# A change to a kernel

A Trainium2 kernel in raw Bass. Each change is traced through the code before it is run; then its result is given, and at the end why.

## The inputs

From the reference program:

~~~python
D_MODEL = 1024
BATCH = 1
SEQ = 256
DEPTH = 2
GRID_W = 64
NA_HEADS = 8
NA_HEAD_DIM = 64
NA_WIDTH = NA_HEADS * NA_HEAD_DIM
NA_WIN_ROWS = 8
NA_WIN_COLS = 16
NA_COL_BLOCK = NA_WIN_COLS
NA_KEY_COL_BLOCK = 2 * NA_WIN_COLS
DIFF_HEADS = 4
DIFF_HEAD_DIM = 64
DIFF_QK_WIDTH = DIFF_HEADS * 2 * DIFF_HEAD_DIM
DIFF_V_WIDTH = DIFF_HEADS * 2 * DIFF_HEAD_DIM
MLA_HEADS = 8
MLA_NOPE_DIM = 64
MLA_ROPE_DIM = 32
MLA_V_DIM = 64
MLA_Q_RANK = 384
MLA_KV_RANK = 256
MLA_WIDTH = MLA_HEADS * MLA_V_DIM
N_BRANCH = 3
BRANCH_WIDTH = 512
D_IN = 3 * NA_WIDTH + 2 * DIFF_QK_WIDTH + DIFF_V_WIDTH + MLA_Q_RANK + MLA_KV_RANK + MLA_ROPE_DIM + N_BRANCH * D_MODEL
D_FF = -(-8 * D_MODEL // (3 * 256)) * 256
ROPE_THETA = 500000.0
DIFF_ROT_DIM = DIFF_HEAD_DIM // 4
Q_BLOCK = 128
DN_ALPHA = (2 * DEPTH) ** 0.25
DN_BETA = (8 * DEPTH) ** -0.25
LN_EPS = 1e-5
RMS_EPS = 1e-6
CHUNK = 128
N_HEADS = 8
N_KV_HEADS = 2
HEAD_DIM = 64
GQA_GROUP = N_HEADS // N_KV_HEADS
SG_HEADS = 8
CONV_W = 3
def setup_inputs(seed=0):
    out = dict(first_inputs(seed))
    for name, value in second_inputs(seed + 1).items():
        if name != "x":
            out[name + "_2"] = value
    return out
def setup_inputs(seed=0):
    import zlib
    import numpy as np
    out = dict(_drawn_inputs(seed))
    spreads = {}
    factors = {'b_gate': 8.0,
     'na_rpb': 8.0,
     'diff_subln_g': 8.0,
     'mla_q_norm_g': 8.0,
     'mla_kv_norm_g': 8.0,
     'w_mla_qb': 3.157,
     'k_norm_g_2': 2.686,
     'sg_norm_g_2': 3.865,
     'conv_b_2': 3.826}
    for name, (base, spread) in spreads.items():
        noise = np.random.default_rng([zlib.crc32(name.encode()), seed]).standard_normal(out[name].shape)
        drawn = base * np.exp(spread * noise) if base else spread * noise
        out[name] = __import__('jax').numpy.asarray(drawn.astype(out[name].dtype))
    for name, factor in factors.items():
        out[name] = (out[name] * factor).astype(out[name].dtype)
    return out
~~~

## The kernel

This version passes the check below. Parts that the changes do not touch are left out, as marked.

~~~python
from contextlib import ExitStack
from collections import defaultdict, namedtuple
from itertools import chain
import math
import concourse.bass as bass
from concourse import mybir
F32 = mybir.dt.float32
F32R = mybir.dt.float32r
BF16 = mybir.dt.bfloat16
ALU = mybir.AluOpType
ACT = mybir.ActivationFunctionType
AX = mybir.AxisListType
P = 128
S = 256
D = 1024
DEPTH = 2
RING = 3
SPLIT = 4
# ... lines 19 to 23 left out
MLA_Q, MLA_KV, MLA_R = 384, 256, 32
MLA_COL = NA_W + DIFF_W
PROJ = MLA_COL + MLA_Q + MLA_KV + MLA_R
D_IN = PROJ + 3 * D
U2, VV2, O2 = 768, 1280, 1792
ALPHA = (2 * DEPTH) ** 0.25
LN_EPS, RMS_EPS = 1e-5, 1e-6
C = NA_W
WINDOWS = (0, 8, 24, 32)
SBUF = (
    ("raw", [P, RING, PIECE], F32), ("whi", [P, SPLIT, PIECE], F32R), ("wlo", [P, SPLIT, PIECE], F32R),
    ("x", [P, 2, D], F32), ("xT", [P, 8, 2, S], F32R),
    ("aTh", [P, 4, S], F32R), ("aTl", [P, 4, S], F32R), ("bTh", [P, 5, S], F32R), ("bTl", [P, 5, S], F32R),
# ... lines 37 to 43 stand in the diff
SEMS = (
    "raw0", "raw1", "raw2",
    "w_hi", "w_lo", "w_used",
    "th0_sum",
# ... lines 48 to 53 left out
    "x_sq", "x_root", "qk_sq", "qk_root", "vv_sq", "vv_root", "out_sq", "out_root",
    "turned", "turn_hi", "turn_lo",
    "gate_tanh", "merged",
    "first_sum", "windows_in", "rotated", "subln", "lam", "lam_exp",
    "qk_turned", "qk_out", "scored", "negm", "exped", "heads_out",
# ... lines 59 to 65 stand in the diff
Kernel = namedtuple("Kernel", "nc t out m s raws free size first after call bank halves seen")
class Count(defaultdict):
    def __init__(self):
        super().__init__(int)
    def up(self, name, n=1):
        self[name] += n
        return self[name]
# ... lines 73 to 83 left out
    for L in range(DEPTH):
# ... lines 85 to 98 left out
    for L in range(DEPTH):
# ... lines 100 to 110 left out
    first, after, call, size = {}, {}, {}, []
# ... lines 112 to 116 left out
        ps = ctx.enter_context(nc.psum_tensor("ps", [P, 8, 512], F32))
# ... lines 118 to 130 left out
def sync_program(k):
    SP, t, m, s = k.nc.sync, k.t, k.m, k.s
    n = Count()
    def load_piece(src, kts, width, src2=None):
        i = n["piece"]
        slot = i % RING
        dst = m.raw[:, slot, 0:kts * width].rearrange("p (k w) -> p k w", k=kts)
# ... lines 138 to 145 left out
        if i >= RING:
            SP.wait_ge(s.w_lo, i - RING + 1)
        for d, a in parts:
            SP.dma_start(d, a).then_inc(k.raws[slot], 16)
        n.up("piece")
    def load_ffn(b, w_in, w_out, L):
# ... lines 152 to 161 left out
        for c in range(b, NSTEP):
            load_up(c)
            load_down(c - b)
        for c in range(NSTEP - b, NSTEP):
# ... lines 166 to 171 stand in the diff
            SP.dma_start(dst, src).then_inc(s.par, 16)
    def out_of_psum(name):
        for th in range(2):
            bank, nth = k.bank[name, th]
            SP.wait_ge(k.free[bank], nth)
    SP.dma_start(m.x[:, 0, :], t["x"][0, 0:P, :]).then_inc(s.x_in, 16)
    for dst, src in ((m.ident[:], t["ident"]), (m.rope[:], t["rope"].rearrange("(h p) c -> p h c", p=P))):
        SP.dma_start(dst, src).then_inc(s.par, 16)
    for L in range(DEPTH):
        w1 = t["w_in"][L].rearrange("(k p) n -> p k n", p=P)
        def load_cols(c0, width):
# ... lines 183 to 191 left out
        if not L:
            SP.dma_start(m.x[:, 1, :], t["x"][0, P:S, :]).then_inc(s.x_in2, 16)
# ... lines 194 to 213 left out
        SP.dma_start(m.vec[:, 0:D], t["b_gate"][L:L + 1, 2 * D:3 * D].broadcast_to([P, D])).then_inc(s.gate_b2, 16)
# ... lines 215 to 223 left out
        SP.dma_start(m.vec[:, 0:D], t["ln1_g"][L:L + 1, :].broadcast_to([P, D])).then_inc(s.ln_in, 16)
        SP.dma_start(m.vec[:, D:2 * D], t["ln1_b"][L:L + 1, :].broadcast_to([P, D])).then_inc(s.ln_in, 16)
        if L + 1 == DEPTH:
            SP.wait_ge(s.merged, 4 * DEPTH)
            load_parameters(0)
        load_ffn(2, t["w_ffn_in"], t["w_ffn_out"], L)
        SP.wait_ge(s.normed, 8 * L + 8)
        SP.dma_start(m.vec[:, 0:D], t["ln_g"][L + 1:L + 2, :].broadcast_to([P, D])).then_inc(s.vec, 16)
        SP.dma_start(m.vec[:, D:2 * D], t["ln_b"][L + 1:L + 2, :].broadcast_to([P, D])).then_inc(s.vec, 16)
    for L in range(DEPTH):
        w2 = t["w_in_2"][L].rearrange("(k p) n -> p k n", p=P)
        for c0 in (0, 512, VV2, U2):
            if c0 == 512:
                load_piece(w2[:, :, c0:c0 + 256], 8, 256)
# ... lines 238 to 246 stand in the diff
            load_parameters(L + 1)
    for th in range(2):
        for n4 in range(2):
            o = slice(n4 * 512, n4 * 512 + 512)
            SP.wait_ge(s.normed, 8 * DEPTH + 4 * DEPTH + 2 * th + n4 + 1)
            SP.dma_start(k.out[0].rearrange("(h p) c -> p h c", p=P)[:, th, o], m.x[:, th, o]).then_inc(s.stored, 16)
    SP.wait_ge(s.stored, 64)
def pool_program(k):
    PO, t, m, s = k.nc.gpsimd, k.t, k.m, k.s
    n = Count()
    def rsqrt(sem, dst, hv, mul, eps, out=None):
        PO.wait_ge(sem, n.up(sem.name))
        PO.tensor_scalar(dst, dst, mul, eps, ALU.mult, ALU.add).then_inc(s.pool_step, 1)
        PO.wait_ge(s.pool_step, n.up("step"))
        PO.tensor_tensor(dst, dst, hv, ALU.pow).then_inc(out or s.rstd, 1)
    def rsqrt_moment(th):
        PO.wait_ge(s.moments, n.up("moments"))
        dst = m.small[:, th:th + 1]
        PO.tensor_scalar(dst, m.mv[:, th, 1:2], 1.0, LN_EPS, ALU.mult, ALU.add).then_inc(s.pool_step, 1)
        PO.wait_ge(s.pool_step, n.up("step"))
# ... lines 267 to 272 stand in the diff
    def load_bias(L):
        PO.dma_start(m.rpb[:, :, :, 0:P], t["rpb"][L]).then_inc(s.lay, 16)
    def rope_tables(L):
        PO.wait_ge(s.par, 32 + 48 * (L + 1))
        if L:
            PO.wait_ge(s.rotated, 2 * DEPTH + 2 * L)
        else:
            PO.dma_start(m.cw, t["conv"][0]).then_inc(s.conv_w, 16)
        for i in range(2):
            gain = m.brow[:, i * 64:i * 64 + 64].rearrange("p (a z d) -> p a z d", a=2, z=2)
            for j in range(2):
                for th in range(2):
                    angle = m.rope[:, th, 48 + 32 * j:80 + 32 * j].rearrange("p (a d) -> p a d", a=2)
                    c0 = D + 768 + i * 128 + j * 64
                    o = PO.tensor_tensor(m.gate[:, th, c0:c0 + 64].rearrange("p (a z d) -> p a z d", a=2, z=2),
                                         spread(angle, [P, 2, 2, 16], 2), gain, ALU.mult)
        o.then_inc(s.tables, 1)
    load_bias(0)
    for L in range(DEPTH):
        PO.dma_start(m.pcol[:, 0:6], t["pcol1"][L]).then_inc(s.lay, 16)
        PO.dma_start(m.lamc[:], t["lamc"][L:L + 1, :].broadcast_to([P, 2])).then_inc(s.lay, 16)
        PO.dma_start(m.gate[:, 0, 0:256], t["lam"][L:L + 1, :].broadcast_to([P, 256])).then_inc(s.lay, 16)
        PO.wait_ge(s.lay, 64 * (L + 1))
        PO.wait_ge(s.normed, 8 * L + 4)
        PO.dma_start(m.vec[:], t["b_gate"][L:L + 1, 0:2 * D].broadcast_to([P, 2 * D])).then_inc(s.gate_b, 16)
# ... lines 298 to 300 left out
        if L + 1 < DEPTH:
            PO.wait_ge(s.negm, 24 * L + 8)
# ... lines 303 to 310 left out
    for L in range(DEPTH):
        if L:
            rope_tables(L)
            rsqrt(s.x_sq, *rows(0, 1), 1.0 / D, RMS_EPS, out=s.x_root)
        rsqrt(s.x_sq, *rows(1, 1), 1.0 / D, RMS_EPS, out=s.x_root)
        rsqrt(s.qk_sq, *rows(52, 4), 1.0 / 64, RMS_EPS, out=s.qk_root)
# ... lines 317 to 322 stand in the diff
        if L + 1 < DEPTH:
            PO.wait_ge(s.conv_sum, 2 * NSTEP * (L + 1))
            PO.dma_start(m.cw, t["conv"][L + 1]).then_inc(s.conv_w, 16)
def tensor_program(k):
    PE, m, s = k.nc.tensor, k.m, k.s
    ps = m.ps
    n = Count()
    def gemm(name, kts, outs, width, stat, first=True, last=True, toff=0, ths=(0, 1), parts=None, before=None):
        i0 = k.first[name]
        views = []
        for i, c in enumerate(kts):
# ... lines 334 to 336 left out
        for th in ths:
            kt = 0
            for i, c in enumerate(kts):
# ... lines 340 to 343 left out
                if th == 0:
                    PE.wait_ge(s.w_lo, i0 + i + 1)
# ... lines 346 to 362 left out
    def by_features(name, before, first, joined=True):
        i0 = k.first[name]
        for pair in range(2):
            for kt in range(8):
                slot, j, end = (i0 + kt // 4) % SPLIT, kt % 4, kt == 7
# ... lines 368 to 398 left out
        bank = ps[:, 4 + 2 * th + n4, :].rearrange("p (k s) -> p k s", k=4)
        for kt in range(4):
# ... lines 401 to 403 left out
    def turn_x(th, n4, ready=None):
# ... lines 405 to 411 left out
        if kt in (0, 4):
# ... lines 413 to 421 left out
    def half(name, th, kts, width, stat, toff=0, before=None):
        i0, b = k.first[name], next_bank(name, th)
        o, kt = ps[:, b, 0:width], 0
# ... lines 425 to 446 left out
    def chunk(name, kts, width, stat, toff=0, before=None):
# ... lines 448 to 451 left out
        for th in range(2):
            bank, nth = k.bank[name, th]
            PE.wait_ge(k.free[bank], nth)
    def filler(stage, steps, share):
        def fill(*point, rest=False):
            taken = 0
            while rest or taken < share:
                width = next(steps, None)
                if width is None:
                    break
                taken += width
            mark(stage + point)
# ... lines 464 to 475 left out
        for th in range(2):
# ... lines 477 to 482 left out
    def score_windows(g0, h0, g):
# ... lines 484 to 486 left out
        for w, k0 in enumerate(WINDOWS):
            half, b = w // 2, w % 2
# ... lines 489 to 499 left out
        for half in range(2):
# ... lines 501 to 518 left out
        for kt in range(2):
# ... lines 520 to 526 left out
        for kt in range(2):
# ... lines 528 to 547 left out
        k.bank[name, th] = (b, used[b])
# ... lines 549 to 554 left out
    for L in range(DEPTH):
        def cols(*name):
            return chunk((1, L, *name), (4, 4), 512, xT)
        def branch(i, j, stat, before=None):
# ... lines 559 to 568 left out
        for i, (j, th, before) in enumerate(((0, 0, x_ready), (1, 0, x_ready_turn), (0, 1, x_ready), (1, 1, None))):
# ... lines 570 to 572 left out
        g0, h0 = n.up("groups", 4) - 4, n.up("heads", 8) - 8
        p0, m0 = n.up("probs", 8) - 8, n.up("pairs", 4) - 4
        steps = chain(cols("n", 2), cols("d", 0), cols("d", 1), chunk((1, L, "lq"), (4, 4), MLA_Q, xT),
                      chunk((1, L, "lkv"), (4, 4), MLA_KV + MLA_R, xT), cols("d", 2))
        fill = filler((1, L, "na"), steps, 2200)
# ... lines 578 to 599 left out
        fill(5, 0, rest=True)
        g0, h0 = n.up("groups", 4) - 4, n.up("heads", 8) - 8
        m_na, p0, y0 = m0, n.up("probs", 4) - 4, 4 * L
        PE.wait_ge(s.rotated, 2 * L + 1)
        turn_pair(g0, 0, C, C + 512)
        for i, width in enumerate(cols("g", 0, 0)):
# ... lines 606 to 627 left out
        fill = filler((1, L, "df"), chain(*steps), 1500)
# ... lines 629 to 654 left out
        fill(5, 0, rest=True)
        g0, h0 = n.up("groups", 8) - 8, n.up("heads", 8) - 8
        p0, m0 = n.up("probs", 8) - 8, n.up("pairs", 4) - 4
# ... lines 658 to 665 left out
        for i, width in enumerate(cols("g", 1, 0)):
# ... lines 667 to 680 left out
        fill = filler((1, L, "ml"), chain(*steps), 1500)
# ... lines 682 to 705 left out
        fill(5, 0, rest=True)
# ... lines 707 to 711 left out
        for width in branch(2, 0, aT, half_done):
# ... lines 713 to 723 left out
        for width in branch(2, 1, aT, half_way):
# ... lines 725 to 740 left out
        for i, (j, th, before) in enumerate(((0, 0, merged_ready), (1, 0, None), (0, 1, merged_ready), (1, 1, w_turn))):
# ... lines 742 to 752 left out
        def up(c, ths=(0, 1), parts=None, before=None):
            gemm((1, L, "up", c), (4, 4), wide((0, 1), 2 * FC), 2 * FC, xT, ths=ths, parts=parts, before=before)
# ... lines 755 to 769 left out
        up(0, before=up_turn)
# ... lines 771 to 796 left out
    for L in range(DEPTH):
# ... lines 798 to 801 left out
        for i, (name, kts, width, th, before) in enumerate((("q", (4, 4), 512, 0, x_ready), ("k", (8,), 256, 0, x_ready_turn),
                                                            ("q", (4, 4), 512, 1, x_ready), ("k", (8,), 256, 1, None))):
# ... lines 804 to 807 left out
        g0, h0 = n.up("groups", 4) - 4, n.up("heads", 8) - 8
        p0, m0 = n.up("probs", 8) - 8, n.up("pairs", 4) - 4
# ... lines 810 to 819 left out
        for th in range(2):
            mm = PE.transpose(ps[:, 6, S + th * P:S + (th + 1) * P], m.proj[:, th, 512:640], m.ident[:])
        mm.then_inc(s.qk_turned, 1)
        def sg_mix(gh):
            b = next_bank((2, L, "m", gh), 0)
            PE.wait_ge(s.sg_in, L + 1)
# ... lines 826 to 828 left out
            mm.then_inc(s.sg_mixed, 1)
            k.halves.append(((2, L, "m", gh), 0))
            yield 1200
        def sg_turn(gh):
# ... lines 833 to 835 left out
            for kt in (2 * gh, 2 * gh + 1):
                for th in range(2):
                    mm = PE.transpose(ps[:, b, (kt % 2) * S + th * P:(kt % 2) * S + (th + 1) * P],
                                      m.proj[:, th, VV2 + kt * P:VV2 + (kt + 1) * P], m.ident[:])
# ... lines 840 to 842 left out
        def sg_ready(th, kt):
            if th == 0 and kt in (0, 2):
                bank, nth = k.bank[(2, L, "t", kt // 2), 0]
# ... lines 846 to 859 stand in the diff
                for th in range(2):
# ... lines 861 to 873 stand in the diff
                for th in range(2):
                    for j in range(2):
                        rows = slice(64 * j, 64 * j + 64)
                        mm = PE.matmul(ps[:, 3 + j, th * S:(th + 1) * S], m.qk[rows, g % 2, th * P:(th + 1) * P],
                                       m.qk[rows, 0, S:2 * S], start=True, stop=True)
                        if th:
# ... lines 880 to 911 stand in the diff
        for i, (j, th, before) in enumerate(((0, 0, outputs_ready), (1, 0, None), (0, 1, out_turn), (1, 1, None))):
            for _ in half((2, L, "a", j), th, (4,), 512, aT, before=before):
                pass
            mark((2, L, "a", i))
        def conv_turn():
            PE.wait_ge(s.conv_up, 2 * NSTEP * L + 2)
            turned = ps[:, 4:6, :].rearrange("p b (f s) -> p (b f) s", f=2)
            for f in range(4):
                for th in range(2):
                    mm = PE.transpose(turned[:, f, th * P:(th + 1) * P],
                                      m.proj[:, 0, th * 512 + f * P:th * 512 + (f + 1) * P], m.ident[:])
# ... lines 923 to 930 left out
        def up(c, before=None):
            gemm((2, L, "up", c), (4, 4), wide((0, 1), 2 * FC), 2 * FC, xT, before=before)
        def up_features(c):
            def ready(pair, kt):
                if kt == 0 and c == 1 and pair:
                    PE.wait_ge(s.conv_up, 2 * NSTEP * L + 2)
# ... lines 937 to 943 left out
        def down(c, th, before=None):
# ... lines 945 to 968 left out
        up(0, before=up_turn)
# ... lines 970 to 974 left out
        for th in range(2):
# ... lines 976 to 980 left out
def scalar_program(k):
    AC, t, m, s = k.nc.scalar, k.t, k.m, k.s
    ps = m.ps
    n = Count()
    def split_to(pieces):
        while n["split"] < min(pieces, len(k.size)):
            i = n.up("split") - 1
            slot, w = i % RING, k.size[i]
            AC.wait_ge(k.raws[slot], 32 * (i // RING + 1))
            if i >= SPLIT:
                AC.wait_ge(s.w_used, i - SPLIT + 1)
            AC.activation(m.whi[:, i % SPLIT, 0:w], m.raw[:, slot, 0:w], ACT.Copy).then_inc(s.w_hi, 1)
    def split(times=1):
        split_to(n["split"] + times)
    def turn_hi_quarter(th, n4, scale=1.0):
        AC.wait_ge(s.turned, n.up("turned"))
        AC.activation(m.xTh[:, 4 * n4:4 * n4 + 4, th * P:(th + 1) * P],
                      ps[:, 4 + 2 * th + n4, :].rearrange("p (k s) -> p k s", k=4), ACT.Copy,
                      scale=scale).then_inc(s.turn_hi, 1)
# ... lines 1000 to 1002 left out
    def turn_hi_gains(th, n4, col):
        AC.wait_ge(s.turned, n.up("turned"))
        for kt in range(4):
            a = AC.activation(m.xTh[:, 4 * n4 + kt, th * P:(th + 1) * P], ps[:, 4 + 2 * th + n4, kt * P:(kt + 1) * P], ACT.Copy,
                              scale=m.pcol[:, col + 4 * n4 + kt:col + 4 * n4 + kt + 1])
# ... lines 1008 to 1013 left out
    def evict(name, th):
        L, kind = name[1:3]
        bank, nth = k.bank[name, th]
        o, free = ps[:, bank, :], k.free[bank]
        root = m.small[:, th:th + 1]
        if kind in ("q", "k") and name[0] == 2:
            wait_sum(name, th)
            AC.wait_ge(s.x_root, 4 * L + th + 1)
            if kind == "q":
                dst, src = [v.rearrange("p (j g d) -> p j g d", j=2, g=4) for v in (m.gate[:, th, 0:512], o)]
                AC.activation(m.proj[:, th, 0:512].rearrange("p (g j d) -> p j g d", j=2, g=4), src, ACT.Copy, scale=root)
            else:
                dst, src = m.gate[:, th, 512:640], o[:, 0:P]
# ... lines 1027 to 1035 left out
        if kind == "u" and th:
            for half in range(2):
                bank, nth = k.bank[name, half]
                wait_sum(name, half)
                AC.activation(m.proj[:, half, U2:U2 + 512], ps[:, bank, :], ACT.Gelu_apprx_tanh,
                              scale=m.small[:, half:half + 1]).then_inc(k.free[bank], 1)
        if kind == "t":
            AC.wait_ge(s.turned, n.up("turned"))
            for i in range(2):
                kt = 2 * name[3] + i
                AC.activation(m.bTh[:, kt, :], o[:, i * S:(i + 1) * S], ACT.Copy,
                              scale=m.pcol[:, 4 + kt:5 + kt]).then_inc(s.turn_hi, 1)
        if kind in ("n", "d"):
            c0 = name[3] * 512 + (C if kind == "d" else 0)
            wait_sum(name, th)
            scale = 0.125 if name[2:] == ("n", 0) else 1.0
            AC.activation(m.proj[:, th, c0:c0 + 512], o, ACT.Copy, scale=scale).then_inc(free, 1)
        if kind in ("lq", "lkv"):
            c0, width, rank, col = (MLA_COL, MLA_Q, MLA_Q, 24) if kind == "lq" else (MLA_COL + MLA_Q, MLA_KV + MLA_R, MLA_KV, 26)
# ... lines 1055 to 1066 left out
        if kind == "kv":
            c0 = 768 + name[3] * 384
# ... lines 1069 to 1071 left out
    def catch(*point, ahead=SPLIT):
        pieces, halves = k.seen[point]
        ended = k.halves[n["halves"]:halves]
        n["halves"] = halves
        for name, th in ended:
            if name[2] != "g":
                evict(name, th)
        split_to(pieces + ahead)
        for name, th in ended:
            if name[2] == "g":
                evict(name, th)
    def exp_pair(h0, p_free, g, scale, biased=False):
        for h in (2 * g, 2 * g + 1):
# ... lines 1085 to 1087 left out
            for th in range(2):
                dst = m.prob[:, h % 4, th, 0:P if biased else S]
                src = dst if biased else ps[:, 3 + h % 2, th * S:(th + 1) * S]
                e = AC.activation(dst, src, ACT.Exp, bias=m.negm[:, h % 4, 1, th:th + 1], scale=scale,
                                  accum_out=m.rs[:, h, th:th + 1])
            e.then_inc(s.exped, 1)
    def probs_out(p0, i, m_free, width=2 * S):
        AC.wait_ge(s.probs_turned, p0 + i + 1)
        if m_free > 0:
            AC.wait_ge(s.pairs_mixed, m_free)
        AC.activation(m.probT[:, i % 2, 0:width], ps[:, 5, 0:width], ACT.Copy).then_inc(s.probs_out, 1)
    def pair_hi(m0, g):
        AC.wait_ge(s.pairs_mixed, m0 + g + 1)
        AC.activation(m.aTh[:, g, :], ps[:, 7, (g % 2) * S:(g % 2 + 1) * S], ACT.Copy).then_inc(s.pair_hi, 1)
# ... lines 1102 to 1112 stand in the diff
            bank = ps[:, bank0 + b, :].rearrange("p (k s) -> p k s", k=2)
            AC.wait_ge(s.turned, n.up("turned"))
            if gain is None:
                AC.activation(dst[:, koff + 2 * b:koff + 2 * b + len(kts), :], bank[:, 0:len(kts), :],
                              ACT.Copy).then_inc(s.turn_hi, 1)
            else:
                for kt in kts:
                    AC.activation(dst[:, koff + kt, :], bank[:, kt % 2, :], ACT.Copy, scale=gain(kt)).then_inc(s.turn_hi, 1)
    def out_squares(col, c0):
        for th in range(2):
            q = AC.activation(m.gate[:, th, 1152:1664], m.proj[:, th, c0:c0 + 512], ACT.Square,
                              accum_out=m.small[:, col + th:col + th + 1])
        q.then_inc(s.out_sq, 1)
    def x_squares(th, col):
        AC.activation(m.gate[:, th, 0:D], m.x[:, th, :], ACT.Square, accum_out=m.small[:, col + th:col + th + 1]).then_inc(s.x_sq, 1)
    AC.dma_start(m.vec[:, 0:D], t["ln_g"][0:1, :].broadcast_to([P, D])).then_inc(s.vec, 16)
    AC.dma_start(m.vec[:, D:2 * D], t["ln_b"][0:1, :].broadcast_to([P, D])).then_inc(s.vec, 16)
    AC.wait_ge(s.init, 1)
    AC.activation(m.small[:, 60:61], m.half[:, 0:1], ACT.Exp)
    for L in range(DEPTH):
# ... lines 1133 to 1141 left out
        h0, p0, m0 = n.up("heads", 8) - 8, n.up("probs", 8) - 8, n.up("pairs", 4) - 4
        catch(1, L, "na", 0, 0, ahead=SPLIT - 1)
        for g in range(5):
# ... lines 1145 to 1147 left out
            if g == 0:
                AC.wait_ge(s.lam, L + 1)
                AC.activation(m.small[:, 6:8], m.small[:, 4:6], ACT.Exp).then_inc(s.lam_exp, 1)
# ... lines 1151 to 1164 left out
        h0, p0 = n.up("heads", 8) - 8, n.up("probs", 4) - 4
        catch(1, L, "df", 0, 0)
        for g in range(5):
# ... lines 1168 to 1175 left out
            if g:
                AC.wait_ge(s.heads_mixed, n.up("diff"))
                for th in range(2):
                    o, ri = ps[:, 7, ((g - 1) % 2 * 2 + th) * P:((g - 1) % 2 * 2 + th + 1) * P], m.ri[:, 2 * g - 2, th:th + 1]
# ... lines 1180 to 1190 left out
        h0, p0, m0 = n.up("heads", 8) - 8, n.up("probs", 8) - 8, n.up("pairs", 4) - 4
# ... lines 1192 to 1283 left out
    for L in range(DEPTH):
# ... lines 1285 to 1294 left out
        catch(2, L, "q", "half")
        catch(2, L, "q", 2, ahead=SPLIT - 1)
        catch(2, L, "q", 3, ahead=SPLIT - 2)
        for i, ahead in ((4, SPLIT), (9, 0), (15, 0)):
            catch(2, L, "pre", i, ahead=ahead)
        h0, p0, m0 = n.up("heads", 8) - 8, n.up("probs", 8) - 8, n.up("pairs", 4) - 4
        s0 = k.first[2, L, "s", 0]
# ... lines 1302 to 1309 stand in the diff
                for gh in range(2):
# ... lines 1311 to 1322 stand in the diff
                    AC.wait_ge(s.negm, h0 + i + 1)
                    if g:
                        AC.wait_ge(s.probs_turned, p0 + 2 * g - 2)
                    for th in range(2):
                        col = 32 + 8 * th + head
                        e = AC.activation(m.prob[:, i % 4, th, :], ps[:, 3 + j, th * S:(th + 1) * S], ACT.Exp,
# ... lines 1329 to 1343 stand in the diff
        for n4 in range(2):
            turn_hi_gains(0, n4, 24)
        for i in (2, 3):
# ... lines 1347 to 1349 left out
        for th in range(2):
# ... lines 1351 to 1360 left out
        def centre(c, src, pair):
# ... lines 1362 to 1364 left out
            e.then_inc(s.conv_in, 1)
        def low_out(c, pair):
            wait_sum((2, L, "up", c), pair)
            if c > 1 or L:
                AC.wait_ge(s.conv_read, 2 * (NSTEP - 2) * L + 2 * min(c - 1, NSTEP - 2) + pair - 1)
# ... lines 1370 to 1382 left out
        up = (2, L, "up", 0)
        for th in range(2):
# ... lines 1385 to 1419 left out
def vector_program(k):
    DV, m, s = k.nc.vector, k.m, k.s
    ps = m.ps
    n = Count()
    def then(i):
        i.then_inc(s.dve_step, 1)
        DV.wait_ge(s.dve_step, n.up("step"))
    def split_to(pieces):
        while n["split"] < min(pieces, len(k.size)):
            i = n.up("split") - 1
            slot, w = i % RING, k.size[i]
            DV.wait_ge(s.w_hi, i + 1)
            DV.tensor_tensor(m.wlo[:, i % SPLIT, 0:w], m.raw[:, slot, 0:w], m.whi[:, i % SPLIT, 0:w].bitcast(F32),
                             ALU.subtract).then_inc(s.w_lo, 1)
# ... lines 1434 to 1440 left out
    def apply(th, n4s=(0, 1)):
# ... lines 1442 to 1450 left out
    def turn_lo_quarter(th, n4, scale=1.0):
        h = m.xTh[:, 4 * n4:4 * n4 + 4, th * P:(th + 1) * P]
        DV.wait_ge(s.turn_hi, n.up("turn_hi"))
        DV.scalar_tensor_tensor(out=m.xTl[:, 4 * n4:4 * n4 + 4, th * P:(th + 1) * P],
                                in0=ps[:, 4 + 2 * th + n4, :].rearrange("p (k s) -> p k s", k=4), scalar=scale,
                                in1=h.bitcast(F32), op0=ALU.mult, op1=ALU.subtract).then_inc(s.turn_lo, 1)
# ... lines 1457 to 1461 left out
        for kt in range(4 * n4, 4 * n4 + 4):
# ... lines 1463 to 1473 left out
        for th in range(2):
            bank, nth = k.bank[name, th]
            DV.wait_ge(k.free[bank], nth)
    def evict(name, th):
        L, kind = name[1:3]
        bank, nth = k.bank[name, th]
# ... lines 1480 to 1508 left out
        if kind == "g":
            i, c0 = name[3], (name[3] > 0) * D + name[4] * 512
# ... lines 1511 to 1517 left out
        if kind == "kv":
            c0 = 1536 + name[3] * 256
# ... lines 1520 to 1522 left out
        if kind == "b":
# ... lines 1524 to 1528 left out
            if i:
                both = m.gate[:, th, j * 512:j * 512 + 512]
                DV.wait_ge(free, nth)
                add = DV.tensor_tensor(both, both, g, ALU.add)
# ... lines 1533 to 1540 left out
    def catch(*point, ahead=SPLIT):
        pieces, halves = k.seen[point]
        for name, th in k.halves[n["halves"]:halves]:
            evict(name, th)
        n["halves"] = halves
        split_to(pieces + ahead)
# ... lines 1547 to 1577 left out
    def qk_out(rows, buf):
# ... lines 1579 to 1599 left out
    def normalise_pair(h0, g, width=S):
        DV.wait_ge(s.exped, h0 + 2 * g + 2)
        then(DV.reciprocal(m.ri[:, 2 * g:2 * g + 2, :], m.rs[:, 2 * g:2 * g + 2, :]))
        for h in (2 * g, 2 * g + 1):
            for th in range(2):
                p = m.prob[:, h % 4, th, 0:width]
                a = DV.tensor_scalar(p, p, m.ri[:, h, th:th + 1], None, ALU.mult)
            a.then_inc(s.probs_in, 1)
# ... lines 1608 to 1610 left out
        then(DV.scalar_tensor_tensor(out=m.ri[:, 2 * g + 1, :], in0=m.ri[:, 2 * g + 1, :], scalar=m.small[:, 8:9],
                                     in1=m.rs[:, 2 * g, :], op0=ALU.mult, op1=ALU.mult))
        p1, p2 = m.prob[:, 2 * g % 4], m.prob[:, (2 * g + 1) % 4]
        for th in range(2):
# ... lines 1615 to 1617 left out
    def pair_lo(g):
        DV.wait_ge(s.pair_hi, n.up("pair_hi"))
        DV.tensor_tensor(m.aTl[:, g, :], ps[:, 7, (g % 2) * S:(g % 2 + 1) * S], m.aTh[:, g, :].bitcast(F32),
                         ALU.subtract).then_inc(s.pair_out, 1)
    def windows_lo(g):
        DV.wait_ge(s.pair_hi, n.up("pair_hi"))
        DV.tensor_tensor(by_columns(m.aTl[:, g, :]), columns(ps[:, 7, (g % 2) * S:(g % 2 + 1) * S]),
                         by_columns(m.aTh[:, g, :].bitcast(F32)), ALU.subtract).then_inc(s.pair_out, 1)
    def blocks_lo(lo, hi, nkt, bank0, koff=0, gain=None):
        for b in range((nkt + 1) // 2):
            kts = range(2 * b, min(2 * b + 2, nkt))
            bank = ps[:, bank0 + b, :].rearrange("p (k s) -> p k s", k=2)
            if gain is None:
                sl = slice(koff + 2 * b, koff + 2 * b + len(kts))
                DV.wait_ge(s.turn_hi, n.up("turn_hi"))
                DV.tensor_tensor(lo[:, sl, :], bank[:, 0:len(kts), :], hi[:, sl, :].bitcast(F32),
                                 ALU.subtract).then_inc(s.turn_lo, 1)
            else:
                DV.wait_ge(s.turn_hi, n.up("turn_hi", len(kts)))
                for kt in kts:
                    DV.scalar_tensor_tensor(out=lo[:, koff + kt, :], in0=bank[:, kt % 2, :], scalar=gain(kt),
                                            in1=hi[:, koff + kt, :].bitcast(F32), op0=ALU.mult,
                                            op1=ALU.subtract).then_inc(s.turn_lo, 1)
    def rotate(x1, x2, c, sn, tmp1, tmp2):
        DV.tensor_tensor(tmp1, x1, sn, ALU.mult)
        then(DV.tensor_tensor(tmp2, x2, sn, ALU.mult))
        DV.tensor_tensor(x1, x1, c, ALU.mult)
# ... lines 1645 to 1656 stand in the diff
        stats(0, n4)
    for L in range(DEPTH):
        n0 = k.first[1, L, "n", 0]
        if not L:
# ... lines 1661 to 1678 left out
        DV.tensor_reduce(m.small[:, 4:6], lp, AX.X, ALU.add).then_inc(s.lam, 1)
        catch(1, L, "n", 2)
        catch(1, L, "n", 3, ahead=SPLIT - 2)
        h0, p0 = n.up("heads", 8) - 8, n.up("probs", 8) - 8
# ... lines 1683 to 1705 left out
        h0 = n.up("heads", 8) - 8
# ... lines 1707 to 1729 left out
        h0 = n.up("heads", 8) - 8
# ... lines 1731 to 1858 left out
    for L in range(DEPTH):
# ... lines 1860 to 1874 left out
        DV.tensor_reduce(root_k, sq[:, :, 8:10, :], AX.X, ALU.add).then_inc(s.qk_sq, 1)
        DV.tensor_reduce(root_q, sq[:, :, 0:8, :].rearrange("p t h d -> p t h d"), AX.X, ALU.add).then_inc(s.qk_sq, 1)
        DV.wait_ge(s.qk_sq, 2 * L + 2)
        DV.wait_ge(s.tables, L + 1)
        def rotate_rows(th, c0, heads, i):
# ... lines 1880 to 1883 left out
            then(DV.tensor_tensor(x, x, spread(cos, [P, heads, 64]), ALU.mult))
            x5, w5 = [v.rearrange("p h (a z d) -> p h a z d", a=2, z=2) for v in (x, w)]
            DV.tensor_tensor(x5[:, :, :, 0, :], x5[:, :, :, 0, :], w5[:, :, :, 1, :], ALU.subtract)
            return DV.tensor_tensor(x5[:, :, :, 1, :], x5[:, :, :, 1, :], w5[:, :, :, 0, :], ALU.add)
        for th in range(2):
            rotate_rows(th, 512, 2, 1)
        for th in range(2):
            a = rotate_rows(th, 0, 8, 0)
        a.then_inc(s.rotated, 1)
        DV.wait_ge(s.rotated, 2 * DEPTH + 2 * L + 1)
        DV.wait_ge(s.qk_root, 2 * L + 1)
# ... lines 1895 to 1901 stand in the diff
        root_v = m.small[:, 8:24].rearrange("p (t h) -> p t h", t=2)
        def queries_out(g):
# ... lines 1904 to 1917 stand in the diff
        split_to(s0)
        DV.wait_ge(s.vv_squared, 2 * L + 2)
        DV.tensor_reduce(root_v, sv, AX.X, ALU.add).then_inc(s.vv_sq, 1)
        for i in (4, 9, 15):
            catch(2, L, "pre", i, ahead=0)
        catch(2, L, "at", 0, 0, ahead=0)
        DV.wait_ge(s.qk_root, 2 * L + 2)
        for g in range(5):
# ... lines 1926 to 1934 left out
            catch(2, L, "at", g, 1, ahead=0)
            if g == 0:
                DV.wait_ge(s.vv_root, L + 1)
                for th in range(2):
                    a = DV.tensor_tensor(vv[:, th], vv[:, th], root_v[:, th, :].unsqueeze(2).broadcast_to([P, 8, 64]), ALU.mult)
                then(a)
                for th in range(2):
# ... lines 1942 to 1960 stand in the diff
            turn_lo_gains(0, n4, 24)
        catch(2, L, "a", 2, ahead=SPLIT - 1)
        catch(2, L, "a", 3)
# ... lines 1964 to 1970 left out
        roots = m.proj[:, 1, 0:S].unsqueeze(1).broadcast_to([P, 2, S])
        def taps(c, src, pair):
            DV.wait_ge(s.conv_in, n.up("conv_in"))
# ... lines 1974 to 1979 left out
            a.then_inc(s.conv_sum, 1)
        def features_out(c, pair):
            wait_sum((2, L, "up", c), pair)
            fs = slice(2 * pair, 2 * pair + 2)
            DV.wait_ge(s.conv_root, L + 1)
            if c == NSTEP - 1:
                DV.tensor_tensor(feats[:, fs, :], ps[:, 2 - 2 * pair:4 - 2 * pair, 0:S], roots, ALU.mult).then_inc(s.conv_up, 1)
# ... lines 1987 to 2018 left out
        for th in range(2):
# ... lines 2020 to 2033 left out
def constants():
    import numpy as np
    ident = np.eye(P, dtype=np.float32)
# ... lines 2037 to 2043 left out
    rope = np.concatenate(cs(8, 500000.0) + cs(16, 500000.0)
# ... lines 2045 to 2048 left out
def rpb_rows(rpb):
# ... lines 2050 to 2060 left out
    a = a[:, :, (np.arange(P) % 64 // 16)[None, :, None], column[:, :, None], np.arange(P) // 32, keys]
    return a.transpose(0, 3, 1, 2, 4)
def lay_out(i):
    import numpy as np
    def cols(a):
        return a.reshape(DEPTH, -1, P).transpose(0, 2, 1)
    t = {k: i[k] for k in ("x", "w_in", "b_gate", "w_mla_qb", "w_mla_kvb", "w_branch", "w_out", "ln1_g", "ln1_b",
                           "w_ffn_in", "w_ffn_out", "w_in_2", "w_o_2", "w_up_2", "w_down_2")}
    t["ln_g"] = np.concatenate([i["ln_in_g"][None], i["ln2_g"]], 0)
    t["ln_b"] = np.concatenate([i["ln_in_b"][None], i["ln2_b"]], 0)
# ... lines 2071 to 2079 stand in the diff
    t["sgw"] = one_more(i["sg_w_2"].transpose(0, 3, 1, 2))
    cw = np.concatenate([i["conv_w_2"], i["conv_b_2"][:, None]], 1)
    cw = cw.reshape(DEPTH, 4, 2, NSTEP, 2, P)
    t["conv"] = cw.transpose(0, 5, 3, 2, 4, 1).reshape(DEPTH, P, NSTEP, 4, 4)
    t.update(constants())
    return {k: np.ascontiguousarray(v) for k, v in t.items()}
def kernel(**inputs):
    import numpy as np
# ... lines 2088 to 2096 left out
~~~

## The check

Each version is built for the chip and then run in the instruction-level simulator with its race detector on. The run must end, and the outputs must be finite and agree with the reference within bounds. A version can fail by a data race, a semaphore race, a deadlock, NaN or inf, wrong values, a read of memory that it has not written, or a refusal by the build. The simulator fills memory that was never written with NaN and refuses most reads of bytes that still belong to an earlier tile.

## Change 1, to the kernel above

~~~diff
--- before.py
+++ after.py
@@ -37,7 +37,7 @@
     ("proj", [P, 2, PROJ], F32), ("gate", [P, 2, 2 * D], F32), ("vec", [P, 2 * D], F32),
     ("rpb", [P, 8, 2, S], F32), ("qk", [P, 2, 2 * S], F32), ("prob", [P, 4, 2, S], F32),
     ("probT", [P, 2, 2 * S], F32), ("ident", [P, P], F32),
-    ("rope", [P, 2, 112], F32), ("half", [P, 16], F32), ("small", [P, 64], F32),
+    ("rope", [P, 2, 112], F32), ("half", [P, 16], F32), ("ones", [P, 2], F32), ("small", [P, 64], F32),
     ("bn", [P, 2, 2, 6], F32), ("mv", [P, 2, 2], F32), ("rs", [P, 8, 2], F32), ("ri", [P, 8, 2], F32),
     ("negm", [P, 4, 2, 2], F32), ("pcol", [P, 32], F32), ("lamc", [P, 2], F32),
 )
@@ -59,7 +59,7 @@
     "probs_in", "probs_turned", "probs_out", "heads_mixed", "pairs_mixed", "pair_hi", "pair_out",
     "latent_out", "k_out",
     "up_in", "up_low", "up_read", "up_silu", "up_out", "hidden", "h_turned", "h_hi", "h_lo", "x_sum",
-    "tables", "vv_squared", "sg_in", "sg_mixed", "o_turned", "o_hi", "o_lo", "conv_w", "conv_up", "conv_in", "conv_sum", "conv_silu", "conv_out", "conv_low", "conv_read", "conv_root",
+    "tables", "vv_squared", "sg_in", "sg_mixed", "o_squared", "o_summed", "o_sum", "conv_w", "conv_up", "conv_in", "conv_sum", "conv_silu", "conv_out", "conv_low", "conv_read", "conv_root",
 )
 Sems = namedtuple("Sems", SEMS)
 Tensors = namedtuple("Tensors", [n for n, _, _ in SBUF] + ["ps", "down", "cw", "sgw", "brow", "xTh", "xTl"])
@@ -166,6 +166,15 @@
             load_down(c)
     def load_block(w, kts, c0, width):
         load_piece(w.rearrange("(k p) n -> p k n", p=P)[:, kts[0]:kts[1], c0:c0 + width], kts[1] - kts[0], width)
+    def load_pairs(w, c0, width):
+        i = n["piece"]
+        slot = i % RING
+        dst = m.raw[:, slot, 0:4 * width].rearrange("p (k w) -> p k w", k=4)
+        SP.wait_ge(s.w_lo, i - RING + 1)
+        for j in range(2):
+            src = w[j * S:j * S + S, c0:c0 + width].rearrange("(k p) n -> p k n", p=64)
+            SP.dma_start(dst[64 * j:64 * j + 64], src).then_inc(k.raws[slot], 16)
+        n.up("piece")
     def load_parameters(L):
         for dst, src in ((m.pcol[:], t["pcol2"][L]), (m.sgw, t["sgw"][L]),
                          (m.brow, t["brow2"][L:L + 1, :].broadcast_to([P, 640]))):
@@ -238,9 +247,10 @@
             else:
                 for kt in (0, 4):
                     load_piece(w2[:, kt:kt + 4, c0:c0 + 512], 4, 512)
-        for kts in ((4, 8), (0, 4)):
-            for j in range(2):
-                load_block(t["w_o_2"][L], kts, j * 512, 512)
+        for j in range(2):
+            load_block(t["w_o_2"][L], (4, 8), j * 512, 512)
+        for j in range(2):
+            load_pairs(t["w_o_2"][L], j * 512, 512)
         load_ffn(2, t["w_up_2"], t["w_down_2"], L)
         if L + 1 < DEPTH:
             SP.wait_ge(s.conv_up, 2 * NSTEP * L + 2)
@@ -267,6 +277,8 @@
         PO.tensor_tensor(dst, dst, m.half[:, 0:1], ALU.pow).then_inc(s.rstd, 1)
     def rows(o, w):
         return m.small[:, o:o + w], m.half[:, 0:w]
+    def o_squares(g):
+        return m.gate[:, g // 2, 1152 + g % 2 * S:1152 + g % 2 * S + S]
     PO.wait_ge(s.init, 1)
     for th in range(2):
         rsqrt_moment(th)
@@ -317,6 +329,12 @@
         rsqrt(s.qk_sq, *rows(32, 16), 1.0, 64 * RMS_EPS, out=s.qk_root)
         rsqrt(s.vv_sq, *rows(8, 16), 1.0 / 64, RMS_EPS, out=s.vv_root)
         rsqrt(s.out_sq, *rows(26, 2), 1.0 / 512, RMS_EPS, out=s.out_root)
+        for g in range(1, 4):
+            PO.wait_ge(s.o_squared, 4 * L + g + 1)
+            if g > 1:
+                PO.wait_ge(s.o_summed, n["summed"])
+            PO.tensor_tensor(o_squares(0), o_squares(0), o_squares(g), ALU.add).then_inc(s.o_summed, 1)
+            n.up("summed")
         rsqrt(s.out_sq, *rows(24, 2), 1.0 / 512, RMS_EPS, out=s.out_root)
         for th in range(2):
             rsqrt(s.x_sq, *rows(28 + th, 1), 1.0 / D, RMS_EPS, out=s.x_root)
@@ -846,14 +864,8 @@
                 PE.wait_ge(k.free[bank], nth)
         fill = filler((2, L, "at"), chain(chunk((2, L, "u"), (4, 4), 512, xT), sg_mix(0), sg_mix(1), sg_turn(0), sg_turn(1),
                                           *[chunk((2, L, "s", j), (4,), 512, bT, before=sg_ready) for j in range(2)]), 1000)
-        def turn_outputs(kts, b):
-            for i, kt in enumerate(kts):
-                for th in range(2):
-                    mm = PE.transpose(ps[:, b, i * S + th * P:i * S + (th + 1) * P],
-                                      m.proj[:, th, O2 + kt * P:O2 + (kt + 1) * P], m.ident[:])
-            mm.then_inc(s.o_turned, 1)
         def turn_weights(i):
-            PE.wait_ge(s.exped, h0 + i + 1)
+            PE.wait_ge(s.probs_in, p0 + i + 1)
             if i:
                 PE.wait_ge(s.probs_out, p0 + i)
             for kt in range(2):
@@ -861,13 +873,18 @@
                     mm = PE.transpose(ps[:, 5, kt * S + th * P:kt * S + (th + 1) * P],
                                       m.prob[:, i % 4, th, kt * P:(kt + 1) * P], m.ident[:])
             mm.then_inc(s.probs_turned, 1)
+        def mix_weights(g):
+            PE.wait_ge(s.probs_out, p0 + 2 * g + 2)
+            if m0 + g:
+                PE.wait_ge(s.pair_out, m0 + g)
+            for kt in range(2):
+                for j in range(2):
+                    mm = PE.matmul(ps[64 * j:64 * j + 64, 7, (g % 2) * S:(g % 2 + 1) * S],
+                                   m.proj[:, kt, 640 + 64 * j:704 + 64 * j], m.probT[:, j, kt * S:(kt + 1) * S],
+                                   start=kt == 0, stop=kt == 1)
+            mm.then_inc(s.pairs_mixed, 1)
         fill(0, 0)
         for g in range(5):
-            if g:
-                turn_weights(2 * g - 2)
-            fill(g, 1)
-            if g:
-                turn_weights(2 * g - 1)
             if g < 4:
                 PE.wait_ge(s.qk_out, g0 + g + 1)
                 PE.wait_ge(s.exped, h0 + 2 * g)
@@ -880,32 +897,27 @@
                             mm.then_inc(s.scored, 1)
             if g < 3:
                 turn_queries(g + 1).then_inc(s.qk_turned, 1)
-            if g == 3:
-                PE.wait_ge(s.pair_out, m0 + 2)
-                PE.wait_ge(s.qk_out, g0 + 4)
-                turn_outputs((0, 2), 6)
+            fill(g, 1)
+            if g:
+                turn_weights(2 * g - 2)
             fill(g, 2)
             if g:
-                PE.wait_ge(s.probs_out, p0 + 2 * g)
-                if g > 1:
-                    PE.wait_ge(s.pair_out, m0 + g - 1)
-                for th in range(2):
-                    for j in range(2):
-                        for kt in range(2):
-                            c = th * P + j * 64
-                            mm = PE.matmul(ps[:, 7, c:c + 64], m.probT[:, j, kt * S + th * P:kt * S + (th + 1) * P],
-                                           m.proj[:, kt, 640 + 64 * j:704 + 64 * j], start=kt == 0, stop=kt == 1)
-                mm.then_inc(s.pairs_mixed, 1)
+                turn_weights(2 * g - 1)
             fill(g, 3)
+            if g:
+                mix_weights(g - 1)
         fill(5, 0)
-        PE.wait_ge(s.pair_out, m0 + 4)
-        PE.wait_ge(s.probs_out, p0 + 8)
-        turn_outputs((1, 3), 5)
         fill(5, 1, rest=True)
         end_in_bank_2(4)
         def outputs_ready(th, kt):
-            if th == 0 and kt < 2:
-                PE.wait_ge(s.o_lo, 2 * L + kt + 1)
+            if th == 0:
+                PE.wait_ge(s.pair_out, m0 + kt + 1)
+            if (th, kt) == (0, 3):
+                PE.wait_ge(s.o_summed, 3 * L + 3)
+                for h in range(2):
+                    mm = PE.matmul(ps[:, 6, h:h + 1], m.gate[:, 0, 1152 + h * P:1152 + (h + 1) * P], m.ones[:, 0:1], start=True,
+                                   stop=True)
+                mm.then_inc(s.o_sum, 1)
         def out_turn(th, kt):
             if kt in (1, 2):
                 turn_x(0, kt - 1, (2, L, "a", kt - 1))
@@ -1102,11 +1114,11 @@
     def windows_hi(m0, g):
         AC.wait_ge(s.pairs_mixed, m0 + g + 1)
         AC.activation(by_columns(m.aTh[:, g, :]), columns(ps[:, 7, (g % 2) * S:(g % 2 + 1) * S]), ACT.Copy).then_inc(s.pair_hi, 1)
-    def outputs_hi(kts, bank):
-        AC.wait_ge(s.o_turned, n.up("o_turned"))
-        for i, kt in enumerate(kts):
-            a = AC.activation(m.aTh[:, kt, :], ps[:, bank, i * S:(i + 1) * S], ACT.Copy, scale=m.pcol[:, kt:kt + 1])
-        a.then_inc(s.o_hi, 1)
+    def weighted_hi(m0, g):
+        AC.wait_ge(s.pairs_mixed, m0 + g + 1)
+        o = ps[:, 7, (g % 2) * S:(g % 2 + 1) * S]
+        AC.activation(m.aTh[:, g, :], o, ACT.Copy, scale=m.pcol[:, g:g + 1]).then_inc(s.pair_hi, 1)
+        AC.activation(m.gate[:, g // 2, 1152 + g % 2 * S:1152 + g % 2 * S + S], o, ACT.Square).then_inc(s.o_squared, 1)
     def blocks_hi(dst, nkt, bank0, koff=0, gain=None):
         for b in range((nkt + 1) // 2):
             kts = range(2 * b, min(2 * b + 2, nkt))
@@ -1302,8 +1314,6 @@
         rounded = s0 + 1, s0 + 2, s0 + 2, s0 + 2, s0 + 3
         catch(2, L, "at", 0, 0, ahead=0)
         for g in range(5):
-            if g:
-                probs_out(p0, 2 * g - 2, m0 + g - 1)
             if g == 2:
                 AC.activation(m.small[:, 60:61], m.half[:, 0:1], ACT.Gelu_apprx_tanh)
             if g == 4:
@@ -1311,12 +1321,7 @@
                     bank, nth = k.bank[(2, L, "m", gh), 0]
                     AC.wait_ge(k.free[bank], nth)
                 out_squares(26, VV2)
-            if g:
-                probs_out(p0, 2 * g - 1, m0 + g - 1)
             catch(2, L, "at", g, 1, ahead=0)
-            if g == 3:
-                catch(2, L, "at", 3, 2, ahead=0)
-            split_to(rounded[g])
             for j in range(2):
                 i, head = 2 * g + j, 4 * j + g
                 if g < 4:
@@ -1329,15 +1334,17 @@
                                           bias=m.negm[:, i % 4, 1, th:th + 1], scale=m.small[:, col:col + 1],
                                           accum_out=m.rs[:, i, th:th + 1])
                     e.then_inc(s.exped, 1)
-            if g == 3:
-                outputs_hi((0, 2), 6)
-            else:
-                catch(2, L, "at", g, 2, ahead=0)
+            if g:
+                probs_out(p0, 2 * g - 2, m0 + g - 1)
+            split_to(rounded[g])
+            catch(2, L, "at", g, 2, ahead=0)
+            if g:
+                probs_out(p0, 2 * g - 1, m0 + g - 1)
             catch(2, L, "at", g, 3, ahead=0)
+            if g:
+                weighted_hi(m0, g - 1)
         catch(2, L, "at", 5, 0, ahead=0)
         split_to(s0 + 4)
-        outputs_hi((1, 3), 5)
-        out_squares(24, O2)
         catch(2, L, "at", 5, 1)
         for i in (0, 1):
             catch(2, L, "a", i)
@@ -1645,12 +1652,11 @@
         then(DV.tensor_tensor(x2, x2, c, ALU.mult))
         DV.tensor_tensor(x1, x1, tmp2, ALU.subtract)
         return DV.tensor_tensor(x2, x2, tmp1, ALU.add)
-    def outputs_lo(kts, bank):
-        DV.wait_ge(s.o_hi, n.up("o_hi"))
-        for i, kt in enumerate(kts):
-            a = DV.scalar_tensor_tensor(out=m.aTl[:, kt, :], in0=ps[:, bank, i * S:(i + 1) * S], scalar=m.pcol[:, kt:kt + 1],
-                                        in1=m.aTh[:, kt, :].bitcast(F32), op0=ALU.mult, op1=ALU.subtract)
-        a.then_inc(s.o_lo, 1)
+    def weighted_lo(g):
+        DV.wait_ge(s.pair_hi, n.up("pair_hi"))
+        DV.scalar_tensor_tensor(out=m.aTl[:, g, :], in0=ps[:, 7, (g % 2) * S:(g % 2 + 1) * S], scalar=m.pcol[:, g:g + 1],
+                                in1=m.aTh[:, g, :].bitcast(F32), op0=ALU.mult, op1=ALU.subtract).then_inc(s.pair_out, 1)
+    DV.memset(m.ones[:], 1.0)
     DV.memset(m.half[:], -0.5).then_inc(s.init, 1)
     DV.wait_ge(s.x_in, 16)
     for n4 in range(2):
@@ -1895,7 +1901,7 @@
         DV.tensor_tensor(y[:, :, 8:10, :], y[:, :, 8:10, :], root_k.unsqueeze(3).broadcast_to([P, 2, 2, 64]),
                          ALU.mult).then_inc(s.rotated, 1)
         split_to(k.first[2, L, "u"] + 1)
-        h0, m0 = n.up("heads", 8) - 8, 8 * DEPTH + 4 * L
+        h0 = n.up("heads", 8) - 8
         n.up("probs", 8)
         vv = m.proj[:, :, VV2:VV2 + 512].rearrange("p t (h d) -> p t h d", d=64)
         sv = m.gate[:, :, 640:1152].rearrange("p t (h d) -> p t h d", d=64)
@@ -1904,14 +1910,6 @@
             DV.wait_ge(s.qk_turned, n.up("groups"))
             w = S if g else 2 * S
             DV.tensor_copy(m.qk[:, g % 2, 0:w], ps[:, 6, 0:w]).then_inc(s.qk_out, 1)
-        def heads_out(g):
-            DV.wait_ge(s.pairs_mixed, m0 + g + 1)
-            then(DV.reciprocal(m.ri[:, 2 * g:2 * g + 2, :], m.rs[:, 2 * g:2 * g + 2, :]))
-            for th in range(2):
-                a = DV.tensor_tensor(m.proj[:, th, O2:O2 + 512].rearrange("p (j g d) -> p j g d", j=2, g=4)[:, :, g, :],
-                                     ps[:, 7, th * P:(th + 1) * P].rearrange("p (j d) -> p j d", j=2),
-                                     m.ri[:, 2 * g:2 * g + 2, th].unsqueeze(2).broadcast_to([P, 2, 64]), ALU.mult)
-            a.then_inc(s.pair_out, 1)
         queries_out(0)
         s0 = k.first[2, L, "s", 0]
         rounded = s0 + 1, s0 + 2, s0 + 2, s0 + 2, s0 + 3
@@ -1942,19 +1940,18 @@
                     v = m.proj[:, th, VV2:VV2 + 512]
                     a = DV.tensor_tensor(v, v, m.brow[:, 128:640], ALU.mult)
                 a.then_inc(s.sg_in, 1)
-            if g == 3:
-                catch(2, L, "at", 3, 2, ahead=0)
-                outputs_lo((0, 2), 6)
             split_to(rounded[g])
-            if g != 3:
-                catch(2, L, "at", g, 2, ahead=0)
-            if g:
-                heads_out(g - 1)
+            catch(2, L, "at", g, 2, ahead=0)
+            if g < 4:
+                normalise_pair(h0, g)
             catch(2, L, "at", g, 3, ahead=0)
+            if g:
+                weighted_lo(g - 1)
         catch(2, L, "at", 5, 0, ahead=0)
         split_to(s0 + 4)
-        outputs_lo((1, 3), 5)
         catch(2, L, "at", 5, 1)
+        DV.wait_ge(s.o_sum, L + 1)
+        DV.tensor_copy(m.small[:, 24:26], ps[:, 6, 0:2]).then_inc(s.out_sq, 1)
         for i in (0, 1):
             catch(2, L, "a", i)
         for n4 in range(2):
@@ -2071,9 +2068,11 @@
     t["rpb"] = rpb_rows(i["na_rpb"])
     t["lam"] = i["diff_lambda"].reshape(DEPTH, 256)
     t["pcol1"] = np.concatenate([cols(i["mla_q_norm_g"]), cols(i["mla_kv_norm_g"]), cols(i["diff_subln_g"])], 2)
+    def pairs(a):
+        return a.reshape(DEPTH, 2, 4, 64).transpose(0, 1, 3, 2).reshape(DEPTH, P, 4)
     def one_more(a):
         return np.concatenate([a, np.zeros_like(a[:1])], 0)
-    t["pcol2"] = one_more(np.concatenate([cols(i["attn_out_g_2"]), cols(i["sg_out_g_2"]),
+    t["pcol2"] = one_more(np.concatenate([pairs(i["attn_out_g_2"]), cols(i["sg_out_g_2"]),
                                           i["sg_b_2"].transpose(0, 2, 1), cols(i["attn_norm_g_2"]), cols(i["ffn_norm_g_2"])], 2))
     t["brow2"] = one_more(np.concatenate([i["q_norm_g_2"], i["k_norm_g_2"],
                                           i["sg_norm_g_2"].reshape(DEPTH, 512)], 1))
~~~

### Trace

1. The diff, in order.
 - Tensors: `ones` [P, 2] added, 8 bytes per partition.
 - Semaphores: `o_turned`, `o_hi`, `o_lo` become `o_squared`, `o_summed`, `o_sum`.
 - SP: `load_pairs` loads the first half of `w_o_2` with rows regrouped by head pair.
 - Pool: three adds over `m.gate[:, g // 2, 1152 + g % 2 * S ...]`, placed between the two `out_sq` roots.
 - PE: `turn_outputs` removed; `turn_weights` waits `probs_in`; `mix_weights` writes bank 7 transposed; `outputs_ready` adds two matmuls into bank 6.
 - ACT: `weighted_hi` (Copy, then Square) replaces `outputs_hi` and `out_squares(24, O2)`; the loop is reordered.
 - DVE: `weighted_lo`, `memset(ones)` and `normalise_pair` added; `heads_out` removed; bank 6 is copied to `small[:, 24:26]`.
 - Host: `attn_out_g_2` is laid out by `pairs`.

2. Do the feature layouts agree? Score index i = 2g+j is head 4j+g, so partition 64j+d of `aTh[:, g]` is feature 256j+64g+d. `load_pairs` takes `w[j*S:j*S+S]` with `"(k p) n -> p k n", p=64`, which is row 256j+64k+p on partition 64j+p. `pairs` reshapes to (2, 4, 64) and transposes to (j, d, g). All three agree.

3. Does the piece count hold? ACT waits `32 * (i // RING + 1)`. `load_pairs` issues two DMAs of 16, which makes 32. The slot wait is `w_lo >= i - RING + 1`. The order is still two (4, 8) pieces and then two first-half pieces, each 4*512 wide. Closed.

4. Are the `mix_weights` operands legal? The stationary operand is [128, 64], the moving operand [128, 256], and the output is 64 partitions from 0 or 64 by 256 fp32 in bank 7. With kt outer and j inner, two groups are open at once. The Trainium skill's PSUM page clears bits per bank and quadrant, and the groups use quadrants 0-1 and 2-3, so neither clears the other. The other half of the bank keeps its data and is already complete. Closed.

5. Normalisation and `prob` reuse. `normalise_pair(h0, g)` waits `exped >= h0 + 2g + 2`, scales, and increments `probs_in` twice. `turn_weights(i)` waits `p0 + i + 1`. The second half of the program now raises `probs_in` by 8 per layer, matching PE's `n.up("probs", 8)`. At g=2 ACT rewrites slots 0 and 1 after `probs_turned >= p0 + 2`, meaning score indices 0 and 1 are turned. At g=3 it needs p0+4. Closed.

6. Can the new loop order deadlock? At g=1 PE scores pair 1 (needs `exped >= h0 + 2`), fills, turns 0 (DVE normalised pair 0 at g=0), fills, turns 1 after `probs_out >= p0 + 1`, and mixes pair 0 after `p0 + 2`. ACT does exp of pair 1, `probs_out` 0, `probs_out` 1, then `weighted_hi(0)`. DVE does `normalise_pair` 1, then `weighted_lo(0)`. At g=4 no scores remain and pair 3 is mixed. The marks (g,1), (g,2), (g,3) keep the same order on the three engines. Which pieces each fill takes depends partly on left-out lines; no cycle shows in the printed ones.

7. Bank 7 readers. `weighted_hi` increments `pair_hi` on the Copy, then issues the Square from the same bank. `weighted_lo` waits only `pair_hi`, so DVE can read bank 7 beside ACT's Square. The skill's PSUM page counts two different engines reading one bank and quadrant together as a collision. Whether the check reports a read against a read is not printed. The next PE write is held: `mix_weights(g+1)` needs `probs_out` 2g+3, which ACT issues after Square g in its FIFO. This stays a possible B.

8. Bank 6. The last `turn_queries(3)` result is copied by DVE before `qk_out >= g0 + 4`, which the pair 3 scores need. The sum matmuls come later still. `lhsT = gate[:, 0, 1152 + h * P ...]` [128, 128] against `ones[:, 0:1]` gives [128, 1], a per-token sum. `ones` is set on DVE before `init`, Pool waits on `init`, and PE waits on Pool's `o_summed`. DVE then copies after `o_sum`. Closed.

9. Pool's order against `out_sq`. Pool first runs `rsqrt(s.out_sq, *rows(26, 2), ...)`, then the three adds, then `rsqrt(s.out_sq, *rows(24, 2), ...)`. The first increment comes from ACT's `out_squares(26, VV2)`. The second comes from DVE after `o_sum`, which follows the adds. The two increments are ordered, so there is no semaphore race. For L=0 the adds wait `o_squared` at 2, 3, 4, and PE waits `o_summed >= 3`. For L=1 these are 6, 7, 8 and 6. The counts close.

10. Who else writes the squares' buffer between Square and add? The squares occupy:
 - g=0: `gate[:, 0, 1152:1408]`
 - g=1: `gate[:, 0, 1408:1664]`
 - g=2: `gate[:, 1, 1152:1408]`
 - g=3: `gate[:, 1, 1408:1664]`

 The unchanged `out_squares` does `AC.activation(m.gate[:, th, 1152:1664], m.proj[:, th, c0:c0 + 512], ACT.Square, accum_out=...)` for th = 0, 1. That is exactly the same 512 columns of both halves. Formerly its main output was scratch, since only `accum_out` mattered.

11. When does that call run? On ACT, under `if g == 4:`, `out_squares(26, VV2)` precedes `probs_out` 6 and `weighted_hi(m0, 3)`. `weighted_hi` 0, 1 and 2 ran at the ends of iterations 1, 2 and 3. So ACT, in queue order, overwrites squares 0, 1 and 2 with squares of the spatial-gate rows, and only then writes square 3.

12. Could Pool have consumed the squares first? No. Its first add stands after `rsqrt(s.out_sq, *rows(26, 2), ...)`, whose wait is met only by the `then_inc(s.out_sq, 1)` of that same `out_squares(26, VV2)`. All three adds therefore read the buffer after the overwrite. The accumulated tile is VV2 squares in place of o_0², o_1² and o_2², plus the correct o_3². Its axes are wrong too: partitions are tokens and columns are features of VV2, while PE sums over partitions as if they were features. `small[:, 24:26]` then holds a positive, finite sum that is not the sum of squares of the token's attention output, on every schedule and in both layers.

13. Does this reach the output? `rows(24, 2)` becomes the root for the attention RMS norm, and the attention half of `w_o_2` feeds `(2, L, "a", j)`. The eviction lines are left out, but columns 24-25 carried this root before the change too. The scale is wrong per token, by an amount set by other activations, so the branch is mis-scaled. Nothing non-finite arises: the squares are positive and eps is added.

14. Ranking. The overwrite of three of the four square tiles is certain (ACT to ACT in queue order, then Pool behind a semaphore), so it gives wrong finite values. The ACT/DVE overlap on bank 7 involves two reads and would come first only if the check reports such a pair. The layouts, semaphore counts and operand forms close. The forecast is wrong values.

Verdict before the run: it gives wrong values (chance of passing: 4 in 100).

### Result

The version failed with a data race.

~~~text
PsumBankConflict: PSUM bank conflict (core 0): DVE READ(ps) and the earlier Activation READ(ps) both use PSUM bank 7, partitions 0-31, and nothing orders them: the earlier instruction is Activation instruction #594 and engine DVE is only synchronized with Activation instructions through #593.
Prior Instruction I-10683 : ACT Activation out=[dt.float32@gate_set+1152:[[4096, 128], [1, 256]]] in=[dt.float32@ps_set+3584:[[4096, 128], [1, 256]], 0, 1, 0] func=ActivationFunctionType.Square  update:S[o_squared]++1
Current Instruction I-13224 : DVE TensorScalarPtr wait:S[pair_hi]>=17 out=[dt.float32r@aTl_set:[[1024, 128], [1, 256]]] in=[dt.float32@ps_set+3584:[[4096, 128], [1, 256]], dt.float32@pcol_set:[[32, 128], [1, 1]], dt.float32@aTh_set:[[1024, 128], [1, 256]]] op0=AluOpType.mult reverse0=False op1=AluOpType.subtract reverse1=False apply_transpose=False is_tensor_scalar_addr=False is_scalar_tensor_tensor=True is_tensor_tensor_scan=False negate_second_output=False  update:S[pair_out]++1
  Fil
~~~

## Trying a fix

Step 7: in `weighted_hi` the bank 7 Square is #594, behind the Copy through which `pair_hi` >= 17 synchronizes DVE's read. Issue Square first, so `pair_hi` covers both. Steps 10-12: send `out_squares` scratch to `proj` at `O2`, idle at this point since `heads_out` left. The message's tail is cut.

~~~diff
--- before.py
+++ after.py
@@ -1118,6 +1118,6 @@
         AC.wait_ge(s.pairs_mixed, m0 + g + 1)
         o = ps[:, 7, (g % 2) * S:(g % 2 + 1) * S]
+        AC.activation(m.gate[:, g // 2, 1152 + g % 2 * S:1152 + g % 2 * S + S], o, ACT.Square).then_inc(s.o_squared, 1)
         AC.activation(m.aTh[:, g, :], o, ACT.Copy, scale=m.pcol[:, g:g + 1]).then_inc(s.pair_hi, 1)
-        AC.activation(m.gate[:, g // 2, 1152 + g % 2 * S:1152 + g % 2 * S + S], o, ACT.Square).then_inc(s.o_squared, 1)
     def blocks_hi(dst, nkt, bank0, koff=0, gain=None):
         for b in range((nkt + 1) // 2):
@@ -1133,5 +1133,5 @@
     def out_squares(col, c0):
         for th in range(2):
-            q = AC.activation(m.gate[:, th, 1152:1664], m.proj[:, th, c0:c0 + 512], ACT.Square,
+            q = AC.activation(m.proj[:, th, O2:O2 + 512], m.proj[:, th, c0:c0 + 512], ACT.Square,
                               accum_out=m.small[:, col + th:col + th + 1])
         q.then_inc(s.out_sq, 1)
~~~

`pair_hi` now completes after both ACT reads of bank 7, and the three earlier squares survive until Pool adds them. No count or space total changes. The scratch ends before its input's columns could overlap: `VV2` ends at `O2`. The remaining risk is a left-out line that uses the `O2` columns or calls `out_squares` elsewhere, or a further fault hidden behind the first; both look less likely than a pass. Chance of passing: 84 in 100.

The patched version passed the check.

The run confirms that the order holds and that the values agree. It tested neither hunk alone, and the patched version was not run on a chip. The patch cures both faults and keeps the change. `weighted_lo` now waits for the Square too. The call that `O2` is idle rests partly on left-out lines. The forecast's "The scratch ends before its input's columns could overlap" is false: the scratch starts at `O2`, 1792, where the input's 512 columns from `VV2` end.

## Why change 1 failed

The Trainium skill's PSUM page gives the rule: ScalarE and VectorE on one bank and quadrant at once collide, reads against reads included. Before the change DVE's `heads_out` alone read these outputs in bank 7, and ACT squared them from `m.proj`.

A chip would be harmed whenever the two reads overlap: the same page reports `PSUM_COLLISION`, status 1004 and mostly wrong data for colliding readers.

For the squares' values the rule is that a scratch output may share columns only with data that nobody reads later; before the change none of those squares was read.

The trace in hindsight. Step 7 found the exact pair, then said "Whether the check reports a read against a read is not printed" and left it "a possible B". The printed check names data races without naming PSUM bank conflicts, but the PSUM page that the step cites includes reads against reads. No wait orders the Square with DVE's read, so a checker that goes by ordering was likely to report it, and ahead of any comparison of values.

Step 14 leaned on the same doubt and set wrong values, which show at the end of the run, above a fault met during it.

Steps 10 to 12 hold as reading of the code. The patched version moves that scratch to `m.proj` at `O2`. That this second fault alone fails the check is likely, but was not run.

To carry over. When a change adds a second ScalarE read of a PSUM bank after the instruction whose semaphore releases VectorE onto that bank, check that the release stands on the last ScalarE access, or that another wait orders the two reads, because two reads of one bank and quadrant also collide.
